# A change to a kernel

A Trainium2 kernel in Tile. Each change is traced through the code before it is run; then its result is given, and at the end why.

## The inputs

From the reference program:

~~~python
D_MODEL = 2048
BATCH = 1
SEQ = 256
DEPTH = 1
D_MIX = D_MODEL
GMLP_WIDTH = D_MIX // 2
GMLP_GROUP = 128
GMLP_HEADS = GMLP_WIDTH // GMLP_GROUP
CHUNK = 128
V_HEAD = 128
MLA_WIDTH = D_MIX - GMLP_WIDTH
MLA_HEADS = MLA_WIDTH // V_HEAD
QK_NOPE = 128
QK_ROPE = 64
Q_RANK = D_MODEL // 4
KV_RANK = D_MODEL // 8
IN_COLS = 2 * GMLP_WIDTH + Q_RANK + KV_RANK + QK_ROPE
D_FF = ((8 * D_MODEL // 3 + 255) // 256) * 256
Q_BLOCK = 128
ROPE_THETA = 10000.0
EPS = 1e-6
N_MOD = 9
kernel_name = "hybrid_gmlp_mla_macaron_adaln_encoder"
_first_inputs = setup_inputs
_narrow_inputs = setup_inputs
~~~

The reference program's inputs, by name, type and shape:

~~~text
x: float32 [1, 256, 2048]
c: float32 [1, 2048]
positions: int32 [1, 256]
w_ada: float32 [1, 2048, 18432]
b_ada: float32 [1, 18432]
ffn1_norm: float32 [1, 2048]
ffn1_w_gate: float32 [1, 2048, 5632]
ffn1_w_up: float32 [1, 2048, 5632]
ffn1_w_down: float32 [1, 5632, 2048]
mix_norm: float32 [1, 2048]
w_in: float32 [1, 2048, 2880]
gmlp_v_norm: float32 [1, 1024]
gmlp_w_s: float32 [1, 8, 128, 128]
gmlp_b_s: float32 [1, 8, 128]
q_lat_norm: float32 [1, 512]
w_uq: float32 [1, 512, 1536]
kv_lat_norm: float32 [1, 256]
w_ukv: float32 [1, 256, 2048]
q_nope_norm: float32 [1, 128]
q_rope_norm: float32 [1, 64]
k_nope_norm: float32 [1, 128]
k_rope_norm: float32 [1, 64]
out_norm_gmlp: float32 [1, 1024]
out_norm_mla: float32 [1, 1024]
w_out: float32 [1, 2048, 2048]
ffn2_norm: float32 [1, 2048]
ffn2_w_gate: float32 [1, 2048, 5632]
ffn2_w_up: float32 [1, 2048, 5632]
ffn2_w_down: float32 [1, 5632, 2048]
final_norm: float32 [1, 2048]
~~~

## The kernel

This version passes the check below. Parts that the changes do not touch are left out, as marked.

~~~python
import math
from contextlib import ExitStack
import concourse.bass as bass
import concourse.tile as tile
from concourse import mybir
from concourse._compat import with_exitstack
F32 = mybir.dt.float32
F32R = mybir.dt.float32r
I32 = mybir.dt.int32
AF = mybir.ActivationFunctionType
ALU = mybir.AluOpType
AX = mybir.AxisListType
PSUM = bass.MemoryType.PSUM
P = 128
D = 2048
T = 256
KT = D // P
FF = 5632
NPG = 22
HALF_PG = 11
FK = 22
GROUPS = (3, 3, 3, 3, 4)
PASSES = ((0, 1), (2,), (3,))
EARLY = 4 * len(PASSES[0])
ADA_UP1 = (0, 2, 4, 4, 1, 1, 4, 2, 2, 2, 4)
ADA_DOWN1 = (1, 1, 1, 1, 2, 1, 0, 0, 1, 2, 2, 0, 1, 0, 1, 1)
ADA_MIX = {
    "ckv": (2, 1, 0, 1), "v0": (0, 1, 0, 1), "v1": (1, 0, 0, 0),
# ... lines 29 to 31 left out
HEADS = 8
EPS = 1e-6
SCALE = (128 + 64) ** -0.5
SH1, SC1, G1, SH2, SC2, G2, SH3, SC3, G3 = range(9)
COLS = {}
_at = 0
# ... lines 38 to 46 left out
NCST = _at
NCST1 = COLS["mix_norm"][0]
def _parts(value, bits, n):
    out = []
    for _ in range(n - 1):
        e = math.floor(math.log2(value))
        q = 2.0 ** (e - bits + 1)
        part = math.floor(value / q) * q
        out.append(part)
        value -= part
    out.append(value)
    return out
TWO_PI_PARTS = _parts(2.0 * math.pi, 11, 4)
@with_exitstack
def encoder_layer(ctx: ExitStack, tc: tile.TileContext, xT, pos, cst, vnorm, w_ada, gu1k, gu1, dn1,
                  win_a, win_b, wuq, wukv, w_sT, wout, gu2, dn2, outT, *gu1g):
    nc = tc.nc
    dve, act, pe, pool, sync = nc.vector, nc.scalar, nc.tensor, nc.gpsimd, nc.sync
    const = ctx.enter_context(tc.tile_pool(name="const", bufs=1))
    rawp = ctx.enter_context(tc.tile_pool(name="rawp", bufs=5))
    splitp = ctx.enter_context(tc.tile_pool(name="splitp", bufs=4))
    nslot = ctx.enter_context(tc.tile_pool(name="nslot", bufs=1))
    tmp = ctx.enter_context(tc.tile_pool(name="tmp", bufs=2))
    psum = ctx.enter_context(tc.tile_pool(name="psum", bufs=4, space=PSUM))
    h = const.tile([P, KT, T], F32, name="h")
    cs1 = const.tile([P, NCST1], F32, name="cs1")
    cs2 = const.tile([P, NCST - NCST1], F32, name="cs2")
    cb = const.tile([P, D], F32, name="cb")
    mods = const.tile([P, 9, KT], F32, name="mods")
    stats = const.tile([P, 192], F32, name="stats")
    ones_d = const.tile([P, 1], F32, name="ones_d")
    ones_w = const.tile([P, 1], F32, name="ones_w")
    half_m = const.tile([P, 16], F32, name="half_m")
    cosn = const.tile([P, 2, 32], F32, name="cosn")
    sinn = const.tile([P, 2, 32], F32, name="sinn")
    def col(name, a=0, b=None):
        s, n = COLS[name]
        cs, s = (cs1, s) if s < NCST1 else (cs2, s - NCST1)
        return cs[:, s + a : s + (n if b is None else b)]
    ident = col("ident")
# ... lines 87 to 93 left out
    mark = {"stat": 0, "dve": None, "act": None}
    def stat(n):
        at = mark["stat"]
        mark["stat"] = at + n
        return stats[:, at : at + n]
    def bank(tag, name):
        return psum.tile([P, 512], F32, tag=tag, name=name)
    def mm(out, w, x, start, stop):
        return pe.matmul(out, w, x, start=start, stop=stop, skip_group_check=True)
    def mod_col(m, d, pieces=1, pinned=False):
        w = rawp.tile([P, D], F32, tag="raw", name=f"ada{m}_{d}")
        sync.dma_start(w, w_ada[m, d])
        def product():
            acc = mods[:, m, d : d + 1]
            for i in range(pieces):
                sl = slice(i * D // pieces, (i + 1) * D // pieces)
                dve.tensor_tensor_reduce(out=w[:, sl], in0=w[:, sl], in1=cb[:, sl], scale=0.5,
                                         scalar=acc if i else 0.0, op0=ALU.mult, op1=ALU.add, accum_out=acc)
# ... lines 112 to 114 left out
        else:
            product()
    def mod_end(m, d0, d1, kind, gain=None):
        v = mods[:, m, d0:d1]
        dve.tensor_tensor(v, v, b_ada[:, m, d0:d1], op=ALU.add)
        if kind == "scale":
            dve.scalar_tensor_tensor(v, v, 1.0, col(gain, d0, d1), op0=ALU.add, op1=ALU.mult)
        elif kind == "gate":
            dve.tensor_scalar(v, v, 0.25, None, op0=ALU.mult)
    plan = []
    for m, kind, gain, d0, d1 in ((SC2, "scale", "mix_norm", 0, KT), (SH2, "shift", None, 0, KT),
                                  (G2, "plain", None, 0, KT), (SC3, "scale", "ffn2_norm", 0, EARLY),
                                  (SH3, "shift", None, 0, EARLY)):
        plan += [(m, d, (m, d0, d1, kind, gain) if d == d1 - 1 else None) for d in range(d0, d1)]
    def ada(n, pieces=1):
        for _ in range(min(n, len(plan))):
            m, d, end = plan.pop(0)
            mod_col(m, d, pieces, True)
            if end:
                mod_end(*end)
    def split(src, n=D, cut=D // 2, second=None):
        raw = rawp.tile([P, D], F32, tag="raw", name="raw")
        sync.dma_start(raw[:, :n], src)
        out = []
        for a, b in ((0, cut), (cut, n)):
            hi = splitp.tile([P, D // 2], F32R, tag="hi", name="whi")[:, : b - a]
            lo = splitp.tile([P, D // 2], F32R, tag="lo", name="wlo")[:, : b - a]
            mark["act"] = act.copy(hi, raw[:, a:b])
            if a and second is not None:
                second.tensor_tensor(lo, raw[:, a:b], hi.bitcast(F32), op=ALU.subtract)
            else:
                mark["dve"] = dve.tensor_tensor(lo, raw[:, a:b], hi.bitcast(F32), op=ALU.subtract)
            out.append((hi, lo))
        return out
    def rstd(ss, n):
        r = stat(n)
        dve.tensor_scalar(ss, ss, EPS, None, op0=ALU.add)
        pool.tensor_tensor(r, ss, half_m[:, :n], op=ALU.pow)
        return r
    class RowNorm:
        def __init__(self, tiles):
            self.acc = tmp.tile([P, T], F32, tag="acc", name="acc")
            self.last = tiles - 1
        def add(self, d, src):
            if d == 0:
                act.activation(self.acc, src, AF.Square)
                return
            sq = tmp.tile([P, T], F32, tag="sq", name="sq")
            act.activation(sq, src, AF.Square)
            if d == self.last:
                self.sq = sq
            else:
                dve.tensor_tensor(self.acc, self.acc, sq, op=ALU.add)
        def done(self, weight, warm=False):
            ps = bank("aux", "ps_ss")
            for src, first in ((self.acc, True), (self.sq, False)):
                for t in range(2):
                    last = mm(ps[:, t : t + 1], src[:, t * P : t * P + P], weight, first and t == 0, not first)
                if warm and first:
                    keep_warm(last, 3)
            return spread(ps, last if warm else None)
    def keep_warm(after, n):
        idle = bank("aux", "idle")
        with tc.issue_after(after.ins):
            for _ in range(n):
                mm(idle[:, :P], ident, cb[:, :P], True, True)
    def spread(ps, warm=None):
# ... lines 182 to 190 left out
        if warm is not None:
            keep_warm(last, 4)
        return rb[:, :T]
    def new_n():
        return (nslot.tile([P, KT, T], F32R, tag="nh", name="nh"), nslot.tile([P, KT, T], F32R, tag="nl", name="nl"))
    def make_n(n, rb, d, sh, gs):
        nr = tmp.tile([P, T], F32, tag="nr", name="nr")
        s = mods[:, sh, d : d + 1]
        hi, lo = n[0][:, d], n[1][:, d]
        dve.scalar_tensor_tensor(nr, h[:, d], mods[:, gs, d : d + 1], rb, op0=ALU.mult, op1=ALU.mult)
        act.activation(hi, nr, AF.Identity, bias=s)
        dve.scalar_tensor_tensor(lo, nr, s, hi.bitcast(F32), op0=ALU.add, op1=ALU.subtract)
    def acc_of(banks, f):
        return banks[f // 2][:, (f % 2) * T : (f % 2) * T + T]
    def gu_chunk(w, banks, n, kt0, nk, first, last):
        kts = [range(kt0, kt0 + (nk + 1) // 2), range(kt0 + (nk + 1) // 2, kt0 + nk)]
        for (whi, wlo), ks in zip(w, kts):
            hi, lo = (x.rearrange("p (k f c) -> p k f c", k=len(ks), f=4) for x in (whi, wlo))
            for k, kt in enumerate(ks):
                for f in range(4):
                    o = acc_of(banks, f)
                    mm(o, hi[:, k, f], n[0][:, kt], first and kt == kt0 and f % 2 == 0, False)
                    mm(o, hi[:, k, f], n[1][:, kt], False, False)
            for k, kt in enumerate(ks):
                for f in range(4):
                    mm(acc_of(banks, f), lo[:, k, f], n[0][:, kt], False, last and kt == kt0 + nk - 1)
    def swiglu(ftmp, src, slot):
        g, u = src[:, :T], src[:, T:]
        th = ftmp.tile([P, T], F32, tag="th", name="th")
        s = ftmp.tile([P, T], F32, tag="sg", name="sg")
        a = ftmp.tile([P, T], F32, tag="a", name="a")
        act.activation(th, g, AF.Tanh, scale=0.5)
        dve.scalar_tensor_tensor(s, th, 1.0, g, op0=ALU.add, op1=ALU.mult)
        dve.tensor_tensor(a, s, u, op=ALU.mult)
        act.copy(slot[:, 0], a)
        dve.tensor_tensor(slot[:, 1], a, slot[:, 0].bitcast(F32), op=ALU.subtract)
    def ffn(gu, dn, n, gate, ada_pg, ada_dn, lead, groups, prep, norm, before_down=None):
        with tc.tile_pool(name="actp", bufs=1) as actp, tc.tile_pool(name="ftmp", bufs=2) as ftmp:
            def tag(pg):
                return "acc" if pg % 2 == 0 else "aux"
            def finish(pg, banks, slots):
                for j in range(2):
                    f = pg * 2 + j
                    slot = actp.tile([P, 2, T], F32R, tag=f"a{f % FK}", name=f"s{f}")
                    swiglu(ftmp, banks[j], slot)
                    slots.append(slot)
            def keep_part(part, pg, banks):
                for j in range(2):
                    f = pg * 2 + j
                    part[f] = actp.tile([P, 512], F32, tag=f"a{f % FK}", name=f"p{f}")
                    act.copy(part[f], banks[j])
            def take_part(part, pg, banks):
                for j in range(2):
                    act.copy(banks[j], part[pg * 2 + j])
            def in_passes(slots):
                part = {}
                for kgs in PASSES:
                    for pg in range(HALF_PG):
                        banks = [bank(tag(pg), "gu") for _ in range(2)]
                        for kg in kgs:
                            prep(kg, pg)
                            w = split(gu[pg, kg])
                            if kg and kg == kgs[0]:
                                take_part(part, pg, banks)
                            gu_chunk(w, banks, n, kg * 4, 4, kg == 0, kg == 3)
                        if kgs[-1] == 3:
                            finish(pg, banks, slots)
                        else:
                            keep_part(part, pg, banks)
            def grouped(slots):
                part = {}
                banks = [bank(tag(pg), "gu") for pg in range(4) for _ in range(2)]
                for kt in range(GROUPS[0]):
                    scale_n = prep(0, kt)
                    w = split(lead[kt], second=pool)
                    scale_n()
                    for half in range(2):
                        hi, lo = (x.rearrange("p (f c) -> p f c", f=8) for x in w[half])
                        for f in range(8):
                            o = acc_of(banks, half * 8 + f)
                            mm(o, hi[:, f], n[0][:, kt], kt == 0 and f % 2 == 0, False)
                            mm(o, hi[:, f], n[1][:, kt], False, False)
                        for f in range(8):
                            mm(acc_of(banks, half * 8 + f), lo[:, f], n[0][:, kt], False, kt == GROUPS[0] - 1)
                todo = []
                kt0 = 0
                for kg, nk in enumerate(GROUPS):
                    cuts = [0, nk] if nk <= 4 else [0, (nk + 1) // 2, nk]
                    for pg in range(0 if kg else 4, HALF_PG):
                        todo += [(kg, kt0, pg, a, b) for a, b in zip(cuts, cuts[1:])]
                    kt0 += nk
                def load(kg, kt0, pg, a, b):
                    if a == 0:
                        prep(kg, pg)
                    return split(groups[kg][pg][:, a * 512 : b * 512], (b - a) * 512, (b - a + 1) // 2 * 512)
                w = load(*todo[0])
                for pg in range(4):
                    keep_part(part, pg, banks[2 * pg : 2 * pg + 2])
                for i, (kg, kt0, pg, a, b) in enumerate(todo):
                    if a == 0:
                        banks = [bank(tag(pg), "gu") for _ in range(2)]
                        if kg:
                            take_part(part, pg, banks)
                    gu_chunk(w, banks, n, kt0 + a, b - a, kg == 0 and a == 0, b == GROUPS[kg])
                    if i + 1 < len(todo):
                        w = load(*todo[i + 1])
                    if b == GROUPS[kg]:
                        if kg < len(GROUPS) - 1:
                            keep_part(part, pg, banks)
                        else:
                            finish(pg, banks, slots)
            for half in range(2):
                pgs = range(half * HALF_PG, half * HALF_PG + HALF_PG)
                slots = []
                if half == 0:
                    (grouped if lead is not None else in_passes)(slots)
                else:
                    for i, pg in enumerate(pgs):
                        banks = [bank(tag(pg), "gu") for _ in range(2)]
                        for kg in range(4):
                            w = split(gu[pg - (HALF_PG if lead is not None else 0), kg])
                            if kg < ada_pg[half][i]:
                                ada(1)
                            gu_chunk(w, banks, n, kg * 4, 4, kg == 0, kg == 3)
                        finish(pg, banks, slots)
                for d in range(KT):
                    if half == 0 and before_down:
                        before_down(d)
                    o = bank("acc" if d % 2 else "aux", "dn")[:, :T]
                    for c2 in range(2):
                        w = split(dn[half, d, c2], 11 * P, 6 * P)
                        if c2 < ada_dn[half][d]:
                            ada(1)
                        for part_, k0 in ((0, 0), (1, 6)):
                            hi, lo = (x.rearrange("p (k c) -> p k c", c=P) for x in w[part_])
                            ks = range(6 if part_ == 0 else 5)
                            for k in ks:
                                a = slots[c2 * 11 + k0 + k]
                                mm(o, hi[:, k], a[:, 0], c2 == 0 and part_ == 0 and k == 0, False)
                                mm(o, hi[:, k], a[:, 1], False, False)
                            for k in ks:
                                mm(o, lo[:, k], slots[c2 * 11 + k0 + k][:, 0], False, c2 == 1 and k0 + k == 10)
                    dve.scalar_tensor_tensor(h[:, d], o, mods[:, gate, d : d + 1], h[:, d], op0=ALU.mult, op1=ALU.add)
                    if half == 1:
                        norm.add(d, h[:, d])
    with tc.tile_pool(name="ctmp", bufs=2) as ctmp:
        c = col("c")
        th = ctmp.tile([P, KT], F32, bufs=1, name="thc")
        act.activation(th, c, AF.Tanh, scale=0.5)
        dve.scalar_tensor_tensor(th, th, 1.0, c, op0=ALU.add, op1=ALU.mult)
        for q in range(4):
            ps = bank("acc", "ps_c")
            for k in range(4):
                kt = 4 * q + k
                mm(ps[:, k * P : k * P + P], th[:, kt : kt + 1].to_broadcast([P, P]), ident, True, True)
            act.copy(cb[:, 512 * q : 512 * q + 512], ps)
        acc = ctmp.tile([P, 4, T], F32, bufs=1, name="accx")
        for q in range(4):
            sq = acc if q == 0 else ctmp.tile([P, 4, T], F32, tag="sqx", name="sqx")
# ... lines 350 to 354 left out
        ps = bank("aux", "ps_x")
# ... lines 356 to 359 left out
    def rotary_tables(tmp):
        pi = const.tile([P, 2], I32, name="pi")
# ... lines 362 to 387 left out
    n1 = new_n()
    rb1 = tmp.tile([P, T], F32, tag="sq", name="rb1")
    act.copy(rb1, rb)
    def scale_shift(d):
        mod_end(SC1, d, d + 1, "scale", "ffn1_norm")
        mod_end(SH1, d, d + 1, "shift")
        make_n(n1, rb1, d, SH1, SC1)
    ahead = {}
    at = 0
    for kg, nk in enumerate(GROUPS[:-1]):
        at += nk
        pgs = range(4 if kg == 0 else 0, HALF_PG)
        jobs = [(m, d) for d in range(at, at + GROUPS[kg + 1]) for m in (SC1, SH1)]
        for i, pg in enumerate(pgs):
            ahead[kg, pg] = jobs[i * len(jobs) // len(pgs) : (i + 1) * len(jobs) // len(pgs)]
    lead_in = [True]
    def prep1(kg, pg):
        if lead_in[0]:
            mod_col(SC1, pg)
            mod_col(SH1, pg)
            lead_in[0] = pg < GROUPS[0] - 1
            return lambda: scale_shift(pg)
        if kg == 1 and pg == 0:
            sync.dma_start(cs2, cst[:, NCST1:])
        for m, d in ahead.get((kg, pg), ()):
            mod_col(m, d)
            if m == SH1:
                scale_shift(d)
    def gate_col(m):
        def load(d):
            mod_col(m, d, 1, True)
            mod_end(m, d, d + 1, "gate")
        return load
    none = [0] * KT
    norm = RowNorm(KT)
    ffn(gu1, dn1, n1, G1, (none, ADA_UP1), (none, ADA_DOWN1), gu1k, gu1g, prep1, norm, gate_col(G1))
    rb2 = norm.done(ones_d, True)
    n2 = new_n()
    with tc.tile_pool(name="mix", bufs=1) as mix, tc.tile_pool(name="mtmp", bufs=1) as mtmp:
        u = mix.tile([P, 2, 1024], F32, name="u")
        vg = mix.tile([P, 2, 1024], F32, name="vg")
        cqT = mix.tile([P, 2, 4, T], F32R, tag="cm", name="cqT")
        ckvT = mix.tile([P, 2, 2, T], F32R, name="ckvT")
        kpeT = mix.tile([P, T], F32, name="kpeT")
        kT = mix.tile([P, 8, T], F32, name="kT")
        vat = mix.tile([P, 2, 1024], F32, name="vat")
        def pair(tag, name, n=512):
            return [bank(tag, name)[:, :n] for _ in range(2)]
        def a_form(w, banks, lhs, kts, first, last):
            per = len(kts) // 2
            for half in range(2):
# ... lines 439 to 445 left out
                for i, kt in enumerate(ks):
                    for t in range(2):
                        mark["pe"] = mm(banks[t], lhs[0][:, kt, t * P : t * P + P], lo[:, i], False,
                                        last and half == 1 and i == per - 1)
        def proj(i, kg, banks, n_ada, prep=False):
            if prep:
                for d in range(kg * 4, kg * 4 + 4):
                    make_n(n2, rb2, d, SH2, SC2)
            w = split(win_a[i, kg])
            ada(n_ada)
            a_form(w, banks, n2, list(range(kg * 4, kg * 4 + 4)), kg == 0, kg == 3)
        def sumsq(src, acc, n, scratch):
            act.activation(scratch, src, AF.Square, scale=1.0 / math.sqrt(n), accum_out=acc)
        def transpose_split(src, kts, dst, gain):
            for k0 in range(0, kts, 2):
                ps = bank("aux", "tp")
# ... lines 462 to 471 left out
        def rotate(dst, x, heads):
            shp = [P, 2, heads, 32]
            ca, sa = cosn.unsqueeze(2).to_broadcast(shp), sinn.unsqueeze(2).to_broadcast(shp)
            x1, x2 = x[:, :, :, :32], x[:, :, :, 32:]
            p1, p2, p3, p4 = (mtmp.tile(shp, F32, tag=f"p{i}", name=f"p{i}") for i in range(4))
            dve.tensor_tensor(p1, x1, ca, op=ALU.mult)
            dve.tensor_tensor(p2, x2, sa, op=ALU.mult)
            dve.tensor_tensor(p3, x1, sa, op=ALU.mult)
            dve.tensor_tensor(p4, x2, ca, op=ALU.mult)
            dve.tensor_tensor(dst[:, :, :, :32], p1, p2, op=ALU.subtract)
            dve.tensor_tensor(dst[:, :, :, 32:], p3, p4, op=ALU.add)
        banks = pair("acc", "cq")
        for kg in range(4):
            proj(0, kg, banks, 0, True)
        rotary_tables(mix.tile([P, 2, 512], F32, tag="g", bufs=2, name="angles"))
        cq = mix.tile([P, 2, 512], F32, tag="g", bufs=2, name="cq")
# ... lines 488 to 493 left out
        banks = pair("acc", "ckv", 320)
        for kg in range(4):
# ... lines 496 to 499 left out
        ckv = mix.tile([P, 2, 512], F32, tag="g", bufs=2, name="ckv")
# ... lines 501 to 512 left out
        vn = mix.tile([P, 1024], F32, tag="pp", bufs=2, name="vn")
        wsT = mix.tile([P, 8, P], F32, tag="pp", bufs=2, name="wsT")
        ssv = stat(4)
        def gelu_v(i, banks):
            for t in range(2):
                v = vg[:, t, i * 512 : i * 512 + 512]
                act.activation(v, banks[t], AF.Gelu_apprx_tanh)
                sumsq(v, ssv[:, 2 * i + t : 2 * i + t + 1], 1024, u[:, t, i * 512 : i * 512 + 512])
        def gelu_u(i, banks):
            for t in range(2):
                act.activation(u[:, t, i * 512 : i * 512 + 512], banks[t], AF.Gelu_apprx_tanh)
        banks = pair("acc", "v0")
        for kg in range(4):
# ... lines 526 to 535 left out
        def kv_proj(w, g, name):
            banks = pair("aux", name)
            cols = slice(g * 512, g * 512 + 512)
            for i in range(2):
                for t in range(2):
                    tok = slice(t * P, t * P + P)
                    mm(banks[t], ckvT[:, 0, i, tok], w[i][0][:, cols], i == 0, False)
                    mm(banks[t], ckvT[:, 1, i, tok], w[i][0][:, cols], False, False)
            for i in range(2):
                for t in range(2):
                    mm(banks[t], ckvT[:, 0, i, t * P : t * P + P], w[i][1][:, cols], False, i == 1)
            return banks
        def k_group(w, g):
            banks = kv_proj(w, g, "kproj")
            kn = mix.tile([P, 2, 512], F32, tag="g", bufs=2, name="kn")
# ... lines 551 to 561 left out
        def k_flip(kn, g):
            for h0 in range(0, 4, 2):
                ps = bank("aux", "tpkn")
                for hd in range(2):
                    for t in range(2):
                        o = hd * T + t * P
                        pe.transpose(ps[:, o : o + P], kn[:, t, (h0 + hd) * P : (h0 + hd) * P + P], ident)
                act.activation(kT[:, g * 4 + h0 : g * 4 + h0 + 2].rearrange("p a b -> p (a b)"), ps, AF.Identity,
                               scale=col("k_nope_norm"))
        def v_group(w, g):
            banks = kv_proj(w, g, "vproj")
            for t in range(2):
                act.copy(vat[:, t, g * 512 : g * 512 + 512], banks[t])
        def q_group(g, tag="aux"):
# ... lines 576 to 578 left out
            qn = mix.tile([P, 2, 512], F32, tag="g", bufs=2, name="qn")
# ... lines 580 to 596 left out
        def q_flip(qn):
# ... lines 598 to 602 left out
            qT = mix.tile([P, 2, T], F32, tag="qT", bufs=2, name="qT")
# ... lines 604 to 607 left out
            qrT = mix.tile([P, T], F32, tag="qrT", bufs=2, name="qrT")
            act.copy(qrT, ps[:, :T])
            return qT, qrT
        banks = pair("acc", "v1")
# ... lines 612 to 628 left out
        banks = pair("acc", "u0")
        for kg in range(4):
# ... lines 631 to 635 left out
        def gate(i):
            for t in range(2):
                sl = slice(i * 512, i * 512 + 512)
                dve.tensor_tensor(u[:, t, sl], u[:, t, sl], vg[:, t, sl], op=ALU.mult)
                sumsq(u[:, t, sl], ssA[:, 2 * i + t : 2 * i + t + 1], 1024, vg[:, t, sl])
        def rstd2(ss):
            dve.tensor_tensor(ss[:, 0:2], ss[:, 0:2], ss[:, 2:4], op=ALU.add)
            return rstd(ss[:, 0:2], 2)
# ... lines 644 to 654 left out
        banks = pair("acc", "u1")
        qT = []
        for kg in range(4):
# ... lines 658 to 665 left out
        def a_rows():
            rA = rstd2(ssA)
            for i in range(2):
                for t in range(2):
                    sl = slice(i * 512, i * 512 + 512)
                    dve.tensor_scalar(u[:, t, sl], u[:, t, sl], rA[:, t : t + 1], None, op0=ALU.mult)
        def a_flip():
            mA = nslot.tile([P, KT, T], F32R, tag="nl", name="mA")
            transpose_split(u, 8, (mA[:, :8], mA[:, 8:]), "out_norm_gmlp")
            return mA
        mT = mix.tile([P, 8, T], F32, tag="cm", name="mT")
        norm_m = RowNorm(8)
        def scores(g, j):
# ... lines 679 to 688 left out
            pp = mix.tile([P, 2, 2, T], F32, tag="pp", bufs=2, name="pp")
# ... lines 690 to 696 left out
        def values(hd, pp, after):
# ... lines 698 to 708 left out
            norm_m.add(hd, mT[:, hd])
        def out_pair(part, dp, m, after=None):
            w = split(wout[part, dp])
            ada(ADA_MIX["outM" if part else "outA"][dp], 2)
# ... lines 713 to 755 left out
        mM = nslot.tile([P, KT, T], F32R, tag="nh", name="mM")
        for k in range(8):
            hr = tmp.tile([P, T], F32, tag="nr", name="hr")
# ... lines 759 to 763 left out
        out_pair(0, 7, mA)
        norm = RowNorm(KT)
        for dp in range(8):
            out_pair(1, dp, mM, norm.add)
        ada(len(plan))
    rb3 = norm.done(ones_d, True)
    n3 = new_n()
    rb3s = tmp.tile([P, T], F32, tag="acc", name="rb3s")
    ahead3 = {}
    cut = EARLY // 4
    chunks = [(kg, pg) for kgs in PASSES[:-1] for pg in range(HALF_PG) for kg in kgs][cut:]
    jobs = [(m, d) for d in range(EARLY, KT) for m in (SC3, SH3)]
    for i, at in enumerate(chunks):
        ahead3[at] = jobs[i * len(jobs) // len(chunks) : (i + 1) * len(jobs) // len(chunks)]
    def prep3(kg, pg):
        if pg == 0 and kg < cut:
            for d in range(kg * 4, kg * 4 + 4):
                make_n(n3, rb3, d, SH3, SC3)
            if kg == 0:
                act.copy(rb3s, rb3)
        for m, d in ahead3.get((kg, pg), ()):
            mod_col(m, d, 1, True)
            if m == SH3:
                mod_end(SC3, d, d + 1, "scale", "ffn2_norm")
                mod_end(SH3, d, d + 1, "shift")
                make_n(n3, rb3s, d, SH3, SC3)
    norm = RowNorm(KT)
    ffn(gu2, dn2, n3, G3, (none, none), (none, none), None, None, prep3, norm, gate_col(G3))
    rb = norm.done(ones_d)
    with tc.tile_pool(name="fin", bufs=1) as fin:
        o = fin.tile([P, KT, T], F32, name="o")
        rbs = fin.tile([P, T], F32, name="rbs")
        for d in range(KT):
            act.activation(h[:, d], h[:, d], AF.Identity, scale=col("final_norm", d, d + 1))
        for eng, a, b in ((dve, 0, 2), (pool, 12, 13), (dve, 2, 4), (pool, 13, 14), (dve, 4, 7), (pool, 14, 15),
# ... lines 799 to 804 left out
def _layout(inputs):
    import numpy as np
    a = {k: np.asarray(v) for k, v in inputs.items()}
    keep = np.ascontiguousarray
    def columns(v, n):
        return v.reshape(n, P).T
    def rows(v):
        return np.broadcast_to(v.reshape(1, -1), (P, v.size))
    def gate_up(g, u):
        w = np.stack([g.reshape(4, 4, P, NPG, 2, P), u.reshape(4, 4, P, NPG, 2, P)], axis=5)
        return keep(w.transpose(3, 0, 2, 1, 4, 5, 6).reshape(NPG, 4, P, D))
    def down(w):
        return keep(w.reshape(2, 2, 11, P, KT, P).transpose(0, 4, 1, 3, 2, 5).reshape(2, KT, 2, P, 11 * P))
    inv_freq = (10000.0 ** (-np.arange(0, 64, 2, dtype=np.float32) / np.float32(64))).astype(np.float32)
    cst = np.concatenate([
        np.eye(P, dtype=np.float32), columns(a["c"], 16), columns(a["b_ada"], 144), columns(a["ffn1_norm"], 16),
        columns(a["mix_norm"], 16), columns(a["ffn2_norm"], 16), columns(a["final_norm"], 16),
        columns(a["q_lat_norm"], 4), columns(a["kv_lat_norm"], 2),
        columns(a["q_nope_norm"], 1), columns(a["k_nope_norm"], 1), columns(a["out_norm_gmlp"], 8),
        columns(a["out_norm_mla"], 8), a["gmlp_b_s"][0].T, rows(a["q_rope_norm"]), rows(a["k_rope_norm"]),
        rows(np.concatenate([inv_freq, inv_freq])),
    ], axis=1)
    w_in = a["w_in"][0]
    parts = [w_in[:, 2048:2560], w_in[:, 1024:1536], w_in[:, 1536:2048], w_in[:, 0:512], w_in[:, 512:1024]]
    win_a = np.stack([p.reshape(4, 4, P, 512).transpose(0, 2, 1, 3).reshape(4, P, D) for p in parts])
    win_b = w_in[:, 2560:].reshape(4, 4, P, 320).transpose(0, 2, 1, 3).reshape(4, P, 1280)
    uq = a["w_uq"][0].reshape(4, P, 4, 2, 192)
    uq = np.concatenate([uq[..., :128].reshape(4, P, 4, 256), uq[..., 128:].reshape(4, P, 4, 128)], axis=-1)
    uq = uq.transpose(2, 1, 0, 3).reshape(4, P, 1536)
    ukv = a["w_ukv"][0].reshape(2, P, 8, 2, P).transpose(3, 1, 0, 2, 4).reshape(2, P, D)
    wout = a["w_out"][0].reshape(2, 8, P, 8, 2, P).transpose(0, 3, 2, 4, 1, 5).reshape(2, 8, P, D)
    gu1 = gate_up(a["ffn1_w_gate"][0], a["ffn1_w_up"][0])
    k_major = gu1[:HALF_PG].reshape(HALF_PG, 4, P, 4, 512).transpose(1, 3, 0, 2, 4).reshape(KT, HALF_PG, P, 512)
    gu1k = keep(k_major[: GROUPS[0], :4].transpose(0, 2, 1, 3).reshape(GROUPS[0], P, D))
    starts = np.cumsum((0,) + GROUPS)
    gu1g = {
        f"gu1_{g}": keep(k_major[starts[g] : starts[g + 1]].transpose(1, 2, 0, 3).reshape(HALF_PG, P, GROUPS[g] * 512))
        for g in range(len(GROUPS))
    }
    return {
        "xT": keep(a["x"][0].T.reshape(KT, P, T).transpose(1, 0, 2)),
        "pos": keep(a["positions"].reshape(2, P).T),
        "cst": keep(cst),
        "vnorm": keep(rows(a["gmlp_v_norm"])),
        "w_ada": keep(a["w_ada"][0].reshape(D, 9, KT, P).transpose(1, 2, 3, 0)),
        "gu1k": gu1k,
        "gu1": keep(gu1[HALF_PG:]),
        "dn1": down(a["ffn1_w_down"][0]),
        "win_a": keep(win_a),
        "win_b": keep(win_b),
        "wuq": keep(uq),
        "wukv": keep(ukv),
        "w_sT": keep(a["gmlp_w_s"][0].transpose(2, 0, 1)),
        "wout": keep(wout),
        "gu2": gate_up(a["ffn2_w_gate"][0], a["ffn2_w_up"][0]),
        "dn2": down(a["ffn2_w_down"][0]),
        **gu1g,
    }
def kernel(**inputs):
    import numpy as _np
    import concourse.bacc as _bacc
    import concourse.tile as _tile
    from concourse import mybir as _mybir
    from concourse.bass_utils import run_bass_kernel_spmd as _run
    nc = _bacc.Bacc("TRN2", target_bir_lowering=False, num_devices=1)
    arrays, args = {}, []
    for name, a in _layout(inputs).items():
        arrays[f"in_{name}_dram"] = a
        args.append(nc.dram_tensor(f"in_{name}_dram", a.shape, _mybir.dt.from_np(a.dtype), kind="ExternalInput").ap())
    out = nc.dram_tensor("out_0_dram", (P, KT, T), F32, kind="ExternalOutput").ap()
    with _tile.TileContext(nc) as tc:
        encoder_layer(tc, *args[:16], out, *args[16:])
    r = _run(nc, [arrays], core_ids=[0])
    got = r.results[0]["out_0_dram"]
    return _np.ascontiguousarray(got.transpose(1, 0, 2).reshape(D, T).T.reshape(1, T, D))
~~~

## The check

Each version is built for the chip and then run in the instruction-level simulator with its race detector on. The run must end, and the outputs must be finite and agree with the reference within bounds. A version can fail by a data race, a semaphore race, a deadlock, NaN or inf, wrong values, a read of memory that it has not written, or a refusal by the build. The simulator fills memory that was never written with NaN and refuses most reads of bytes that still belong to an earlier tile. Tile gives a tile its slot at its first write; tiles of one tag take their slots in the order in which the code first writes them, while other ready work may be reordered; a deadlock over slots is found when the kernel is built.

## Change 1, to the kernel above

~~~diff
--- before.py
+++ after.py
@@ -1,5 +1,6 @@
 import math
 from contextlib import ExitStack
+from functools import partial
 import concourse.bass as bass
 import concourse.tile as tile
 from concourse import mybir
@@ -17,12 +18,11 @@
 KT = D // P
 FF = 5632
 NPG = 22
-HALF_PG = 11
-FK = 22
+FIRST = 14
 GROUPS = (3, 3, 3, 3, 4)
 PASSES = ((0, 1), (2,), (3,))
 EARLY = 4 * len(PASSES[0])
-ADA_UP1 = (0, 2, 4, 4, 1, 1, 4, 2, 2, 2, 4)
+ADA_UP1 = (0, 2, 4, 4, 4, 4, 4, 4)
 ADA_DOWN1 = (1, 1, 1, 1, 2, 1, 0, 0, 1, 2, 2, 0, 1, 0, 1, 1)
 ADA_MIX = {
     "ckv": (2, 1, 0, 1), "v0": (0, 1, 0, 1), "v1": (1, 0, 0, 0),
@@ -58,8 +58,8 @@
     return out
 TWO_PI_PARTS = _parts(2.0 * math.pi, 11, 4)
 @with_exitstack
-def encoder_layer(ctx: ExitStack, tc: tile.TileContext, xT, pos, cst, vnorm, w_ada, gu1k, gu1, dn1,
-                  win_a, win_b, wuq, wukv, w_sT, wout, gu2, dn2, outT, *gu1g):
+def encoder_layer(ctx: ExitStack, tc: tile.TileContext, outT, *, xT, pos, cst, vnorm, w_ada, gu1k, gu1, dn1a,
+                  dn1b, win_a, win_b, wuq, wukv, w_sT, wout, gu2, dn2a, dn2b, **gu1g):
     nc = tc.nc
     dve, act, pe, pool, sync = nc.vector, nc.scalar, nc.tensor, nc.gpsimd, nc.sync
     const = ctx.enter_context(tc.tile_pool(name="const", bufs=1))
@@ -200,63 +200,87 @@
         dve.scalar_tensor_tensor(nr, h[:, d], mods[:, gs, d : d + 1], rb, op0=ALU.mult, op1=ALU.mult)
         act.activation(hi, nr, AF.Identity, bias=s)
         dve.scalar_tensor_tensor(lo, nr, s, hi.bitcast(F32), op0=ALU.add, op1=ALU.subtract)
-    def acc_of(banks, f):
-        return banks[f // 2][:, (f % 2) * T : (f % 2) * T + T]
+    def token(t):
+        return slice(t * P, t * P + P)
     def gu_chunk(w, banks, n, kt0, nk, first, last):
         kts = [range(kt0, kt0 + (nk + 1) // 2), range(kt0 + (nk + 1) // 2, kt0 + nk)]
         for (whi, wlo), ks in zip(w, kts):
-            hi, lo = (x.rearrange("p (k f c) -> p k f c", k=len(ks), f=4) for x in (whi, wlo))
+            hi, lo = (x.rearrange("p (k c) -> p k c", k=len(ks)) for x in (whi, wlo))
             for k, kt in enumerate(ks):
-                for f in range(4):
-                    o = acc_of(banks, f)
-                    mm(o, hi[:, k, f], n[0][:, kt], first and kt == kt0 and f % 2 == 0, False)
-                    mm(o, hi[:, k, f], n[1][:, kt], False, False)
+                for t in range(2):
+                    mm(banks[t], n[0][:, kt, token(t)], hi[:, k], first and kt == kt0, False)
+                    mm(banks[t], n[1][:, kt, token(t)], hi[:, k], False, False)
             for k, kt in enumerate(ks):
-                for f in range(4):
-                    mm(acc_of(banks, f), lo[:, k, f], n[0][:, kt], False, last and kt == kt0 + nk - 1)
-    def swiglu(ftmp, src, slot):
+                for t in range(2):
+                    mark["gu"] = mm(banks[t], n[0][:, kt, token(t)], lo[:, k], False, last and kt == kt0 + nk - 1)
+    def swiglu(ftmp, src):
         g, u = src[:, :T], src[:, T:]
         th = ftmp.tile([P, T], F32, tag="th", name="th")
         s = ftmp.tile([P, T], F32, tag="sg", name="sg")
-        a = ftmp.tile([P, T], F32, tag="a", name="a")
+        a = ftmp.tile([P, T], F32, tag="a", bufs=4, name="a")
         act.activation(th, g, AF.Tanh, scale=0.5)
         dve.scalar_tensor_tensor(s, th, 1.0, g, op0=ALU.add, op1=ALU.mult)
         dve.tensor_tensor(a, s, u, op=ALU.mult)
-        act.copy(slot[:, 0], a)
-        dve.tensor_tensor(slot[:, 1], a, slot[:, 0].bitcast(F32), op=ALU.subtract)
+        return a
     def ffn(gu, dn, n, gate, ada_pg, ada_dn, lead, groups, prep, norm, before_down=None):
         with tc.tile_pool(name="actp", bufs=1) as actp, tc.tile_pool(name="ftmp", bufs=2) as ftmp:
             def tag(pg):
                 return "acc" if pg % 2 == 0 else "aux"
+            flips = []
             def finish(pg, banks, slots):
-                for j in range(2):
-                    f = pg * 2 + j
-                    slot = actp.tile([P, 2, T], F32R, tag=f"a{f % FK}", name=f"s{f}")
-                    swiglu(ftmp, banks[j], slot)
-                    slots.append(slot)
+                a = [swiglu(ftmp, banks[t]) for t in range(2)]
+                slot = actp.tile([P, 2, 2, T], F32R, tag=f"a{pg % FIRST}", name=f"s{pg}")
+                slots += [(slot[:, 0, j], slot[:, 1, j]) for j in range(2)]
+                def flip():
+                    ps = bank(tag(pg), "tps")
+                    with tc.issue_after(mark["gu"].ins):
+                        for j in range(2):
+                            for t in range(2):
+                                o = j * T + t * P
+                                pe.matmul(ps[:, o : o + P], a[t][:, j * P : j * P + P], ident, start=o == 0, stop=True,
+                                          is_transpose=True, skip_group_check=True)
+                    hi, lo = (slot[:, i].rearrange("p a b -> p (a b)") for i in range(2))
+                    act.copy(hi, ps)
+                    dve.tensor_tensor(lo, ps, hi.bitcast(F32), op=ALU.subtract)
+                flips.append(flip)
+            def turn(n=1):
+                for _ in range(min(n, len(flips))):
+                    flips.pop(0)()
             def keep_part(part, pg, banks):
-                for j in range(2):
-                    f = pg * 2 + j
-                    part[f] = actp.tile([P, 512], F32, tag=f"a{f % FK}", name=f"p{f}")
-                    act.copy(part[f], banks[j])
+                part[pg] = actp.tile([P, 2, 512], F32, tag=f"a{pg % FIRST}", name=f"p{pg}")
+                for t in range(2):
+                    act.copy(part[pg][:, t], banks[t])
             def take_part(part, pg, banks):
-                for j in range(2):
-                    act.copy(banks[j], part[pg * 2 + j])
+                for t in range(2):
+                    act.copy(banks[t], part[pg][:, t])
+            def run(steps, part, slots):
+                def begin(pg, kt0, nk, opens, load, more):
+                    w = load()
+                    if not opens:
+                        return w, banks
+                    new = [bank(tag(pg), "gu") for _ in range(2)]
+                    if kt0:
+                        take_part(part, pg, new)
+                    return w, new
+                banks = None
+                w, banks = begin(*steps[0])
+                for i, (pg, kt0, nk, opens, load, more) in enumerate(steps):
+                    gu_chunk(w, banks, n, kt0, nk, kt0 == 0, kt0 + nk == KT)
+                    if not opens or nk == 4:
+                        turn()
+                    old = banks
+                    if i + 1 < len(steps):
+                        w, banks = begin(*steps[i + 1])
+                    if kt0 + nk == KT:
+                        finish(pg, old, slots)
+                    elif not more:
+                        keep_part(part, pg, old)
             def in_passes(slots):
-                part = {}
-                for kgs in PASSES:
-                    for pg in range(HALF_PG):
-                        banks = [bank(tag(pg), "gu") for _ in range(2)]
-                        for kg in kgs:
-                            prep(kg, pg)
-                            w = split(gu[pg, kg])
-                            if kg and kg == kgs[0]:
-                                take_part(part, pg, banks)
-                            gu_chunk(w, banks, n, kg * 4, 4, kg == 0, kg == 3)
-                        if kgs[-1] == 3:
-                            finish(pg, banks, slots)
-                        else:
-                            keep_part(part, pg, banks)
+                def load(pg, kg):
+                    prep(kg, pg)
+                    return split(gu[pg, kg])
+                run([(pg, kg * 4, 4, kg == kgs[0], partial(load, pg, kg), kg != kgs[-1])
+                     for kgs in PASSES for pg in range(FIRST) for kg in kgs], {}, slots)
             def grouped(slots):
                 part = {}
                 banks = [bank(tag(pg), "gu") for pg in range(4) for _ in range(2)]
@@ -265,71 +289,67 @@
                     w = split(lead[kt], second=pool)
                     scale_n()
                     for half in range(2):
-                        hi, lo = (x.rearrange("p (f c) -> p f c", f=8) for x in w[half])
-                        for f in range(8):
-                            o = acc_of(banks, half * 8 + f)
-                            mm(o, hi[:, f], n[0][:, kt], kt == 0 and f % 2 == 0, False)
-                            mm(o, hi[:, f], n[1][:, kt], False, False)
-                        for f in range(8):
-                            mm(acc_of(banks, half * 8 + f), lo[:, f], n[0][:, kt], False, kt == GROUPS[0] - 1)
-                todo = []
+                        hi, lo = (x.rearrange("p (f c) -> p f c", f=2) for x in w[half])
+                        for f in range(2):
+                            for t in range(2):
+                                o = banks[half * 4 + f * 2 + t]
+                                mm(o, n[0][:, kt, token(t)], hi[:, f], kt == 0, False)
+                                mm(o, n[1][:, kt, token(t)], hi[:, f], False, False)
+                        for f in range(2):
+                            for t in range(2):
+                                mm(banks[half * 4 + f * 2 + t], n[0][:, kt, token(t)], lo[:, f], False, False)
+                def load(kg, pg, a, b):
+                    if a == 0:
+                        prep(kg, pg)
+                    w = split(groups[kg][pg][:, a * 512 : b * 512], (b - a) * 512, (b - a + 1) // 2 * 512)
+                    if kg == 0 and pg == 4:
+                        for q in range(4):
+                            keep_part(part, q, banks[2 * q : 2 * q + 2])
+                    return w
+                steps = []
                 kt0 = 0
                 for kg, nk in enumerate(GROUPS):
                     cuts = [0, nk] if nk <= 4 else [0, (nk + 1) // 2, nk]
-                    for pg in range(0 if kg else 4, HALF_PG):
-                        todo += [(kg, kt0, pg, a, b) for a, b in zip(cuts, cuts[1:])]
+                    for pg in range(0 if kg else 4, FIRST):
+                        steps += [(pg, kt0 + a, b - a, a == 0, partial(load, kg, pg, a, b), b < nk)
+                                  for a, b in zip(cuts, cuts[1:])]
                     kt0 += nk
-                def load(kg, kt0, pg, a, b):
-                    if a == 0:
-                        prep(kg, pg)
-                    return split(groups[kg][pg][:, a * 512 : b * 512], (b - a) * 512, (b - a + 1) // 2 * 512)
-                w = load(*todo[0])
-                for pg in range(4):
-                    keep_part(part, pg, banks[2 * pg : 2 * pg + 2])
-                for i, (kg, kt0, pg, a, b) in enumerate(todo):
-                    if a == 0:
-                        banks = [bank(tag(pg), "gu") for _ in range(2)]
-                        if kg:
-                            take_part(part, pg, banks)
-                    gu_chunk(w, banks, n, kt0 + a, b - a, kg == 0 and a == 0, b == GROUPS[kg])
-                    if i + 1 < len(todo):
-                        w = load(*todo[i + 1])
-                    if b == GROUPS[kg]:
-                        if kg < len(GROUPS) - 1:
-                            keep_part(part, pg, banks)
-                        else:
-                            finish(pg, banks, slots)
+                run(steps, part, slots)
+            def rest(slots):
+                def load(pg, kg):
+                    w = split(gu[pg - (FIRST if lead is not None else 0), kg])
+                    if kg < ada_pg[pg - FIRST]:
+                        ada(1)
+                    return w
+                run([(pg, kg * 4, 4, kg == 0, partial(load, pg, kg), kg < 3)
+                     for pg in range(FIRST, NPG) for kg in range(4)], {}, slots)
             for half in range(2):
-                pgs = range(half * HALF_PG, half * HALF_PG + HALF_PG)
                 slots = []
-                if half == 0:
+                if half:
+                    rest(slots)
+                else:
                     (grouped if lead is not None else in_passes)(slots)
-                else:
-                    for i, pg in enumerate(pgs):
-                        banks = [bank(tag(pg), "gu") for _ in range(2)]
-                        for kg in range(4):
-                            w = split(gu[pg - (HALF_PG if lead is not None else 0), kg])
-                            if kg < ada_pg[half][i]:
-                                ada(1)
-                            gu_chunk(w, banks, n, kg * 4, 4, kg == 0, kg == 3)
-                        finish(pg, banks, slots)
+                chunks, size = ((2, FIRST), (1, 2 * (NPG - FIRST)))[half]
+                cut = (size + 1) // 2
                 for d in range(KT):
                     if half == 0 and before_down:
                         before_down(d)
                     o = bank("acc" if d % 2 else "aux", "dn")[:, :T]
-                    for c2 in range(2):
-                        w = split(dn[half, d, c2], 11 * P, 6 * P)
-                        if c2 < ada_dn[half][d]:
-                            ada(1)
-                        for part_, k0 in ((0, 0), (1, 6)):
+                    for c2 in range(chunks):
+                        w = split(dn[half][d, c2], size * P, cut * P)
+                        if half and not c2 and ada_dn[d]:
+                            ada(ada_dn[d])
+                        for part_, (k0, k1) in enumerate(((0, cut), (cut, size))):
                             hi, lo = (x.rearrange("p (k c) -> p k c", c=P) for x in w[part_])
-                            ks = range(6 if part_ == 0 else 5)
-                            for k in ks:
-                                a = slots[c2 * 11 + k0 + k]
-                                mm(o, hi[:, k], a[:, 0], c2 == 0 and part_ == 0 and k == 0, False)
-                                mm(o, hi[:, k], a[:, 1], False, False)
-                            for k in ks:
-                                mm(o, lo[:, k], slots[c2 * 11 + k0 + k][:, 0], False, c2 == 1 and k0 + k == 10)
+                            if part_:
+                                turn()
+                            for k in range(k0, k1):
+                                a = slots[c2 * size + k]
+                                mm(o, hi[:, k - k0], a[0], c2 == 0 and k == 0, False)
+                                mm(o, hi[:, k - k0], a[1], False, False)
+                            for k in range(k0, k1):
+                                mark["gu"] = mm(o, lo[:, k - k0], slots[c2 * size + k][0], False,
+                                                c2 == chunks - 1 and k == size - 1)
                     dve.scalar_tensor_tensor(h[:, d], o, mods[:, gate, d : d + 1], h[:, d], op0=ALU.mult, op1=ALU.add)
                     if half == 1:
                         norm.add(d, h[:, d])
@@ -396,7 +416,7 @@
     at = 0
     for kg, nk in enumerate(GROUPS[:-1]):
         at += nk
-        pgs = range(4 if kg == 0 else 0, HALF_PG)
+        pgs = range(4 if kg == 0 else 0, FIRST)
         jobs = [(m, d) for d in range(at, at + GROUPS[kg + 1]) for m in (SC1, SH1)]
         for i, pg in enumerate(pgs):
             ahead[kg, pg] = jobs[i * len(jobs) // len(pgs) : (i + 1) * len(jobs) // len(pgs)]
@@ -420,7 +440,7 @@
         return load
     none = [0] * KT
     norm = RowNorm(KT)
-    ffn(gu1, dn1, n1, G1, (none, ADA_UP1), (none, ADA_DOWN1), gu1k, gu1g, prep1, norm, gate_col(G1))
+    ffn(gu1, (dn1a, dn1b), n1, G1, ADA_UP1, ADA_DOWN1, gu1k, [gu1g[f"gu1_{g}"] for g in range(len(GROUPS))], prep1, norm, gate_col(G1))
     rb2 = norm.done(ones_d, True)
     n2 = new_n()
     with tc.tile_pool(name="mix", bufs=1) as mix, tc.tile_pool(name="mtmp", bufs=1) as mtmp:
@@ -771,10 +791,10 @@
     rb3s = tmp.tile([P, T], F32, tag="acc", name="rb3s")
     ahead3 = {}
     cut = EARLY // 4
-    chunks = [(kg, pg) for kgs in PASSES[:-1] for pg in range(HALF_PG) for kg in kgs][cut:]
+    steps = [(kg, pg) for kgs in PASSES[:-1] for pg in range(FIRST) for kg in kgs][cut:]
     jobs = [(m, d) for d in range(EARLY, KT) for m in (SC3, SH3)]
-    for i, at in enumerate(chunks):
-        ahead3[at] = jobs[i * len(jobs) // len(chunks) : (i + 1) * len(jobs) // len(chunks)]
+    for i, at in enumerate(steps):
+        ahead3[at] = jobs[i * len(jobs) // len(steps) : (i + 1) * len(jobs) // len(steps)]
     def prep3(kg, pg):
         if pg == 0 and kg < cut:
             for d in range(kg * 4, kg * 4 + 4):
@@ -788,7 +808,7 @@
                 mod_end(SH3, d, d + 1, "shift")
                 make_n(n3, rb3s, d, SH3, SC3)
     norm = RowNorm(KT)
-    ffn(gu2, dn2, n3, G3, (none, none), (none, none), None, None, prep3, norm, gate_col(G3))
+    ffn(gu2, (dn2a, dn2b), n3, G3, none, none, None, None, prep3, norm, gate_col(G3))
     rb = norm.done(ones_d)
     with tc.tile_pool(name="fin", bufs=1) as fin:
         o = fin.tile([P, KT, T], F32, name="o")
@@ -811,10 +831,12 @@
     def rows(v):
         return np.broadcast_to(v.reshape(1, -1), (P, v.size))
     def gate_up(g, u):
-        w = np.stack([g.reshape(4, 4, P, NPG, 2, P), u.reshape(4, 4, P, NPG, 2, P)], axis=5)
+        w = np.stack([g.reshape(4, 4, P, NPG, 2, P), u.reshape(4, 4, P, NPG, 2, P)], axis=4)
         return keep(w.transpose(3, 0, 2, 1, 4, 5, 6).reshape(NPG, 4, P, D))
-    def down(w):
-        return keep(w.reshape(2, 2, 11, P, KT, P).transpose(0, 4, 1, 3, 2, 5).reshape(2, KT, 2, P, 11 * P))
+    def down(name, w):
+        w = w.reshape(2 * NPG, P, KT, P)
+        a, b = w[: 2 * FIRST].reshape(2, FIRST, P, KT, P), w[2 * FIRST :].reshape(1, 2 * (NPG - FIRST), P, KT, P)
+        return {name + x: keep(v.transpose(3, 0, 2, 1, 4).reshape(KT, len(v), P, -1)) for x, v in (("a", a), ("b", b))}
     inv_freq = (10000.0 ** (-np.arange(0, 64, 2, dtype=np.float32) / np.float32(64))).astype(np.float32)
     cst = np.concatenate([
         np.eye(P, dtype=np.float32), columns(a["c"], 16), columns(a["b_ada"], 144), columns(a["ffn1_norm"], 16),
@@ -834,11 +856,11 @@
     ukv = a["w_ukv"][0].reshape(2, P, 8, 2, P).transpose(3, 1, 0, 2, 4).reshape(2, P, D)
     wout = a["w_out"][0].reshape(2, 8, P, 8, 2, P).transpose(0, 3, 2, 4, 1, 5).reshape(2, 8, P, D)
     gu1 = gate_up(a["ffn1_w_gate"][0], a["ffn1_w_up"][0])
-    k_major = gu1[:HALF_PG].reshape(HALF_PG, 4, P, 4, 512).transpose(1, 3, 0, 2, 4).reshape(KT, HALF_PG, P, 512)
+    k_major = gu1[:FIRST].reshape(FIRST, 4, P, 4, 512).transpose(1, 3, 0, 2, 4).reshape(KT, FIRST, P, 512)
     gu1k = keep(k_major[: GROUPS[0], :4].transpose(0, 2, 1, 3).reshape(GROUPS[0], P, D))
     starts = np.cumsum((0,) + GROUPS)
     gu1g = {
-        f"gu1_{g}": keep(k_major[starts[g] : starts[g + 1]].transpose(1, 2, 0, 3).reshape(HALF_PG, P, GROUPS[g] * 512))
+        f"gu1_{g}": keep(k_major[starts[g] : starts[g + 1]].transpose(1, 2, 0, 3).reshape(FIRST, P, GROUPS[g] * 512))
         for g in range(len(GROUPS))
     }
     return {
@@ -848,8 +870,8 @@
         "vnorm": keep(rows(a["gmlp_v_norm"])),
         "w_ada": keep(a["w_ada"][0].reshape(D, 9, KT, P).transpose(1, 2, 3, 0)),
         "gu1k": gu1k,
-        "gu1": keep(gu1[HALF_PG:]),
-        "dn1": down(a["ffn1_w_down"][0]),
+        "gu1": keep(gu1[FIRST:]),
+        **down("dn1", a["ffn1_w_down"][0]),
         "win_a": keep(win_a),
         "win_b": keep(win_b),
         "wuq": keep(uq),
@@ -857,7 +879,7 @@
         "w_sT": keep(a["gmlp_w_s"][0].transpose(2, 0, 1)),
         "wout": keep(wout),
         "gu2": gate_up(a["ffn2_w_gate"][0], a["ffn2_w_up"][0]),
-        "dn2": down(a["ffn2_w_down"][0]),
+        **down("dn2", a["ffn2_w_down"][0]),
         **gu1g,
     }
 def kernel(**inputs):
@@ -867,13 +889,13 @@
     from concourse import mybir as _mybir
     from concourse.bass_utils import run_bass_kernel_spmd as _run
     nc = _bacc.Bacc("TRN2", target_bir_lowering=False, num_devices=1)
-    arrays, args = {}, []
+    arrays, args = {}, {}
     for name, a in _layout(inputs).items():
         arrays[f"in_{name}_dram"] = a
-        args.append(nc.dram_tensor(f"in_{name}_dram", a.shape, _mybir.dt.from_np(a.dtype), kind="ExternalInput").ap())
+        args[name] = nc.dram_tensor(f"in_{name}_dram", a.shape, _mybir.dt.from_np(a.dtype), kind="ExternalInput").ap()
     out = nc.dram_tensor("out_0_dram", (P, KT, T), F32, kind="ExternalOutput").ap()
     with _tile.TileContext(nc) as tc:
-        encoder_layer(tc, *args[:16], out, *args[16:])
+        encoder_layer(tc, out, **args)
     r = _run(nc, [arrays], core_ids=[0])
     got = r.results[0]["out_0_dram"]
     return _np.ascontiguousarray(got.transpose(1, 0, 2).reshape(D, T).T.reshape(1, T, D))
~~~

### Trace

1. Hunks in order.
- Imports `partial`; `HALF_PG`, `FK` become `FIRST = 14`; `ADA_UP1` has 8 entries; arguments by keyword, `dn` split into a/b.
- `gu_chunk`: `n` is stationary, weights move 512 wide, one bank per token tile.
- `swiglu` returns `a` (tag "a", `bufs=4`).
- `finish` queues `flip` (new "tps" bank on `tag(pg)`, four transposes, hi/lo into `slot` [P,2,2,T]); `keep_part`/`take_part` use [P,2,512], tags a0..a13.
- `run`/`begin` open the next step's banks ahead; `in_passes`, `grouped`, `rest` use it.
- Down loop: 2 chunks of 14, or 1 of 16; `turn()` inside.
- `ahead`, `ahead3`, calls, `_layout` follow `FIRST`.

2. Shapes. With `axis=4` the 512 columns per k are gate j0, j1, up j0, j1, so `g = src[:, :T]`, `u = src[:, T:]` match. `a[t][:, j*P:]` transposed to `o = j*T + t*P` gives [feature, j, token], matching `slot[:, i, j]`. Half 0: `size*P` = 1792, cut 896; half 1: 2048, cut 1024; both fit `hi` of 1024. `slots` has 28 and 16 entries; the largest indices are 14+13 = 27 and 15. `ADA_UP1` sums to 26, as did the old tuple; `ada_pg[pg - FIRST]` reaches index 7. `partial`, `token`, `mark["gu"]` are set before use.

3. Accumulation bits. Is a seeded bank overwritten? `take_part` writes by ScalarE and matmuls follow with `start` false (`kt0 == 0` is false). The Trainium skill, "PSUM — Partial Sum Buffer", states that such matmuls add only where the bit is set. Earlier "gu" groups set all 512 columns after their one start. In `flip`, `start=o == 0` clears once and the four fp32 transposes cover 512 columns, which that page says set their bits. Down banks write only `[:, :T]`, leaving 256..511 clear, but in ffn2 pass 0 opens 28 banks with start before any `take_part`, cycling both tags. Full bits then hold if those cover all four slots per tag.

4. Space. `actp` grows from 22×2 KiB = 44 KiB to 14×4 KiB = 56 KiB; tag "a" from 2 to 4 KiB. Per partition: `h` 16, `cb` 8, rawp 40, splitp 32, nslot 32, tmp 6, `cs1`+`cs2`+small about 4, ftmp 8, actp 56: 202 KiB. That is about 6 KiB under the roughly 208 KiB usable; lines 87 to 93 are left out. A refusal is possible but not shown.

5. PSUM slots, `grouped` early steps. The pool has `bufs=4` per tag. The lead holds all 8 banks; `load` at `kg == 0 and pg == 4` runs `keep_part` for them before `new` is taken. Afterwards each tag holds the current or next pair: at most pg and pg+2 in turn, freed by `keep_part(part, pg, old)`. Groups 0 to 3 have `nk` 3 and `opens` true, so no `turn()`. Closed by `keep_part`.

6. Last group of `grouped` (`nk == 4`, `kt0` 12, every step finishes). Step order: `gu_chunk(pg)`, `turn()` = flip(pg-1), `begin(pg+1)`, `finish(pg)`.
- pg 0: acc holds gu0 (2). begin(1): aux gu1 (2). `swiglu` reads gu0.
- pg 1: flip(0) takes acc tps0; begin(2) takes acc gu2 pair. gu0 is freed by `swiglu`, tps0 by its copy and subtract. Writes precede in code order what they wait on nowhere.
- slot0 on tag a0 is first written in flip(0); part0 was read by `take_part` in begin(0), earlier. Free.
- Tag "a": a(pg-1) is read at flip in step pg, before finish(pg) writes; 4 slots suffice.
- pg 13: flip(12), finish(13); flip(13) stays queued.

7. Down loop, half 0, d = 0. `o` is on "aux". `turn()` fires at `c2 = 0, part_ = 1`: flip(13), tag aux, with o and tps live, 2 of 4. slot13 holds entries 26, 27, read only at `c2 = 1`, k = 12, 13, after the flip. Written before read.

8. `rest`, half 1. Every step has `nk == 4`, so `turn()` runs each step. finish(14) comes after step (14, kg 3); flip(14) runs after `gu_chunk` of (15, kg 0). slot14 takes tag a0, released when half 0's down matmuls end, earlier on the same code path. acc: begin(16) opens in step (15, 3); gu14 and tps14 are done. `begin` with `not opens` returns the enclosing `banks`, which is the current pair. finish(21) leaves flip(21) queued.

9. Down loop, half 1, d = 0. `chunks, size` = 1, 16; `cut` = 8. `part_ = 0` reads slots 0..7 (pg 14..17), all flipped. `part_ = 1` calls `turn()` before its matmuls; k = 14, 15 read slot21, now written. flip(21) is aux with `o` aux: separate live tiles, so the transpose's start clears another bank than `o`. `issue_after(mark["gu"].ins)` points at the last lo matmul of part 0, an earlier instruction; no cycle.

10. `in_passes` and `prep3`. Is anything moved across a lifetime? Steps are (0,0), (0,1), (1,0)… `begin(step 0)` calls `prep3(0,0)`: `make_n` with `rb3` in PSUM and the copy to `rb3s`. In step 0, after `gu_chunk`, begin(step 1) calls `prep3(1,0)`, the last read of `rb3`. pg 0 uses acc; pg 1 opens aux only in begin(step 2), later. `spread` is partly left out, so the tag of `rb3` is unseen. `ahead3` has 16 jobs over 42−2 = 40 steps: d 8..11 (jobs 0..7) fall in indices below 20; the sliced list has 26 steps of pass 0, then 14 of pass 1. n[8..11] is ready before pass 1; job 15 falls at index 39, (kg 2, pg 13), loaded before pass 2's first `gu_chunk`. In ffn1 the jobs of `ahead[kg, 13]` likewise precede group kg+1. Part tags: new part[pg] is written after `take_part` read the old one.

11. The flip's two readers. `act.copy(hi, ps)` and `dve.tensor_tensor(lo, ps, hi…)` read one bank, ordered through `hi`; one PSUM input only. The transpose is fp32 in, fp32 out, [128,128], with `ident` moving. `float32r` stationary `n[..][:, kt, token]` with a 512-column moving operand fits the bank limit. Whether `pe.matmul` accepts `is_transpose` the Trainium skill does not say.

12. Splitp slots. `begin` loads the next `split` while the current one is consumed: 2+2 tiles per tag, `bufs=4`. The current pair's matmuls are already written before the load. ScalarE order at a pass step: hi copies of next, `take_part(next)`, then `keep_part(old)`; next uses the other tag, whose pairs were kept earlier.

13. Weighing. No certain fault was found. Possible ones, ranked: a space refusal (step 4, about 6 KiB margin with unseen lines), the `is_transpose` form, and stale bits under `take_part`. The riskiest new access is the read of slot21 at half 1, d = 0, closed by `if part_: turn()` standing before the `range(k0, k1)` matmuls. The forecast is a pass.

Verdict before the run: it passes the check (chance of passing: 66 in 100).

### Result

The version passed the check.

## Why change 1 passed

A near version read memory that it had not written, or went out of bounds:

~~~text
RuntimeError: Attempt to read data for sbuf tensor s21_6211 (id: 990) accessed memory that's potentially conflicting with
  - s7_2757 (line 232, id: 505)
~~~

From that version to this one:

~~~diff
--- before.py
+++ after.py
@@ -342,12 +342,13 @@
                         for part_, (k0, k1) in enumerate(((0, cut), (cut, size))):
                             hi, lo = (x.rearrange("p (k c) -> p k c", c=P) for x in w[part_])
+                            if part_:
+                                turn()
                             for k in range(k0, k1):
                                 a = slots[c2 * size + k]
                                 mm(o, hi[:, k - k0], a[0], c2 == 0 and k == 0, False)
-                                mark["gu"] = mm(o, hi[:, k - k0], a[1], False, False)
-                            if part_:
-                                turn()
+                                mm(o, hi[:, k - k0], a[1], False, False)
                             for k in range(k0, k1):
-                                mm(o, lo[:, k - k0], slots[c2 * size + k][0], False, c2 == chunks - 1 and k == size - 1)
+                                mark["gu"] = mm(o, lo[:, k - k0], slots[c2 * size + k][0], False,
+                                                c2 == chunks - 1 and k == size - 1)
                     dve.scalar_tensor_tensor(h[:, d], o, mods[:, gate, d : d + 1], h[:, d], op0=ALU.mult, op1=ALU.add)
                     if half == 1:
~~~

The most exposed place is the last queued `flip` of half 1. `finish` appends `slot` to `slots` at once, but only `flip` writes it, and `run` ends with the flip of pg 21 still in `flips`.

At d = 0 of half 1, `size` is 16 and `cut` is 8. So `part_` 1 runs k = 8..15, and k = 14, 15 are `s21`. Here `if part_: turn()` stands before `for k in range(k0, k1)`, so `act.copy(hi, ps)` and the subtract into `lo` come before those reads.

In the near version `turn()` came after the hi matmuls, which read `a[0]` and `a[1]` of `s21` unwritten. Its tag is `a{pg % FIRST}`, and 21 % 14 = 7, the tag of `s7`. That is the pair in the message: `s21_6211` against `s7_2757`.

The deciding rule is the check's: a tile gets its slot at its first write, and most reads of bytes still belonging to an earlier tile are refused, as the message shows for `s21`.

Half 0 was safe in both orders, since `s13` (entries 26, 27) is read only at `c2` = 1. In the original kernel `swiglu` wrote each slot inside `finish`. On a chip the near version would likely multiply `s7`'s stale values (not run).

The trace in hindsight. Step 9 decided it: `turn()` precedes the matmuls that read `s21`, and step 13 ranked that access riskiest. The counts hold on recount: `ADA_UP1` sums to 26, space to about 202 KiB, job 15 falls at index 39 of 40.

Step 3 left open whether every slot of both tags had its bits set before `take_part`. Step 4 rested on left-out lines, step 10 on the unseen tag of `rb3` in `spread`, and step 11 left `is_transpose` open. The pass settles space, `is_transpose` and the slots held around `rb3` for this build. It settles the bits for the simulator only; the chip is not run.

To carry over. When the write of a tile is deferred through a queue such as `flips`, find the entry still queued when the producing loop ends. Check, for each chunk size, that the drain call precedes the first matmul whose index reaches that tile.
